# A change to a kernel

A Trainium2 kernel in Tile. Each change is traced through the code before it is run; then its result is given, and at the end why.

## The inputs

From the reference program:

~~~python
D_MODEL = 1024
BATCH = 1
SEQ = 1024
DEPTH = 1
CHUNK = 64
Q_BLOCK = 128
EPS = 1e-6
POOL_WIDTH = D_MODEL // 4
POOL_WINDOWS = (2, 4, 8, 16)
POOL_GROUPS = len(POOL_WINDOWS)
POOL_GROUP = POOL_WIDTH // POOL_GROUPS
GLA_WIDTH = D_MODEL // 4
GLA_HEADS = 4
GLA_HEAD_DIM = GLA_WIDTH // GLA_HEADS
GLA_GATE_RANK = 16
GLA_TAU = 16.0
FOX_WIDTH = D_MODEL - POOL_WIDTH - GLA_WIDTH
FOX_HEAD_DIM = 64
FOX_HEADS = FOX_WIDTH // FOX_HEAD_DIM
D_FF = ((-(-8 * D_MODEL // 3)) + 255) // 256 * 256
IN_SIZES = (POOL_WIDTH,
            GLA_WIDTH, GLA_WIDTH, GLA_WIDTH, GLA_WIDTH,
            GLA_GATE_RANK,
            FOX_WIDTH, FOX_WIDTH, FOX_WIDTH,
            FOX_HEADS)
IN_WIDTH = sum(IN_SIZES)
N_MIXERS = 3
PLE_DIM = 256
MLA_HEADS = 16
MLA_Q_LORA = 384
MLA_KV_LORA = 256
MLA_NOPE = 64
MLA_ROPE = 32
MLA_V = 64
MLA_WIDTH = MLA_HEADS * MLA_V
MLA_IN = MLA_Q_LORA + MLA_KV_LORA + MLA_ROPE + MLA_WIDTH
ROPE_THETA = 10000.0
CONV_WIDTH = 3
CONV_DIM = D_MODEL
def setup_inputs(seed=0):
    out = dict(first_inputs(seed))
    for name, value in second_inputs(seed + 1).items():
        if name != "x":
            out[name + "_2"] = value
    return out
def setup_inputs(seed=0):
    import zlib
    import numpy as np
    out = dict(_drawn_inputs(seed))
    spreads = {}
    factors = {'ln1': 3.611,
     'b_a': 4.171,
     'gla_gn': 8.0,
     'ln2': 4.472,
     'ln_f': 2.897,
     'norm_g_2': 8.0,
     'mla_q_norm_2': 8.0,
     'mla_kv_norm_2': 8.0,
     'p_2': 4.55,
     'ple_proj_2': 4.549,
     'ple_gate_2': 8.0}
    for name, (base, spread) in spreads.items():
        noise = np.random.default_rng([zlib.crc32(name.encode()), seed]).standard_normal(out[name].shape)
        drawn = base * np.exp(spread * noise) if base else spread * noise
        out[name] = __import__('jax').numpy.asarray(drawn.astype(out[name].dtype))
    for name, factor in factors.items():
        out[name] = (out[name] * factor).astype(out[name].dtype)
    return out
~~~

## The kernel

This version passes the check below. Parts that the changes do not touch are left out, as marked.

~~~python
from contextlib import ExitStack
import numpy as np
import concourse.bass as bass
import concourse.tile as tile
from concourse import mybir
from concourse.masks import make_identity
F32 = mybir.dt.float32
F32R = mybir.dt.float32r
I32 = mybir.dt.int32
AF = mybir.ActivationFunctionType
ALU = mybir.AluOpType
AX = mybir.AxisListType
PSUM = bass.MemoryType.PSUM
DRAM = bass.MemoryType.DRAM
P = 128
T = 1024
D = 1024
EPS = 1e-6
NEG = -1.0e30
SCALE = float(np.float32(96 ** -0.5))
def f(ap):
    return ap.bitcast(F32)
class K:
# ... lines 24 to 26 left out
    def pool(self, name, bufs=1, space=None, side=None):
        kw = {}
        if space is not None:
            kw["space"] = space
        else:
            if side:
                kw["side"] = side
        if space is not DRAM:
            kw["reuse_waits"] = "tile"
        return self.tc.tile_pool(name=name, bufs=bufs, **kw)
    def dump(self, name, ap, dst=None):
        if name in self.dbg:
            d = self.dbg[name]
            self.nc.sync.dma_start(d if dst is None else dst(d), ap)
    def split(self, hi, lo, src, scale=None):
        nc = self.nc
        if scale is None:
            nc.scalar.copy(hi, src)
            nc.vector.tensor_tensor(lo, src, f(hi), ALU.subtract)
        else:
            nc.scalar.activation(hi, src, AF.Copy, scale=scale)
            nc.vector.scalar_tensor_tensor(lo, src, scale, f(hi), ALU.mult, ALU.subtract)
    def mm3(self, ps, lh, ll, rh, rl, first, last):
        mm = self.nc.tensor.matmul
        mm(ps, lh, rh, start=first, stop=False)
        mm(ps, lh, rl, start=False, stop=False)
        mm(ps, ll, rh, start=False, stop=last)
# ... lines 54 to 61 left out
    def to_T(self, h, tb, hi, lo, pp, tag="tp"):
# ... lines 63 to 69 left out
    def t16(self):
        return [self.big.tile([P, 8, 512], F32R, tag="t16", name="t16") for _ in range(4)]
    def load_w(self, src, n, pool, hi_tag="whi", lo_tag="wlo", st_tag="wst", bufs=None):
# ... lines 73 to 75 left out
        kw = {} if bufs is None else {"bufs": bufs}
        hi = pool.tile([P, n], F32R, tag=hi_tag, name="whi", **kw)
        lo = pool.tile([P, n], F32R, tag=lo_tag, name="wlo", **kw)
        self.split(hi, lo, st[:, :n])
        return hi, lo
    def run(self):
        with ExitStack() as ctx:
# ... lines 83 to 86 left out
            else:
                self.v_cm.close()
# ... lines 89 to 95 left out
            else:
                self.big_cm.close()
    def consts(self, ctx):
        nc = self.nc
        cp = ctx.enter_context(self.pool("cp"))
        self.cp = cp
        self.dp = ctx.enter_context(self.pool("dp", space=DRAM))
        self.sm = ctx.enter_context(self.pool("sm", bufs=4))
        self.open_big()
        self.stage = ctx.enter_context(self.pool("stage", bufs=2))
# ... lines 106 to 130 left out
    def phase0(self):
        nc, I = self.nc, self.I
        dp = self.dp
        hT = self.t16()
        self.hi, self.lo = [hT[0], hT[2]], [hT[1], hT[3]]
        hi, lo = self.hi, self.lo
# ... lines 137 to 140 left out
        with ExitStack() as ctx:
            wp = ctx.enter_context(self.pool("w0", bufs=2))
            pm = ctx.enter_context(self.pool("pm", bufs=5, space=PSUM))
            pt = ctx.enter_context(self.pool("pt", bufs=3, space=PSUM))
            gp = ctx.enter_context(self.pool("graw"))
            gv = gp.tile([P, 8, 256], F32, tag="gv", name="gv")
            sg = gp.tile([P, 8, 256], F32, tag="sg", name="sg")
# ... lines 148 to 156 stand in the diff
                    st = self.stage.tile([P, 1024], F32, tag="wst", name="wst")[:, :m * n]
                    nc.sync.dma_start(st, I[f"win_m{u}"][:, k0 * n:(k0 + m) * n])
# ... lines 159 to 170 stand in the diff
                xs = []
                def load_x(tb):
                    x = xp.tile([P, 1024], F32, tag="x", name="x", bufs=4)
                    nc.sync.dma_start(x, I["x"][tb * P:(tb + 1) * P, :])
                    xs.append(x)
                load_x(0)
                g1 = self.bcast(xp, "ln1", 1024)
                w0 = unit_w(tw, 0, 272)
                load_x(1)
                for tb in range(8):
# ... lines 181 to 186 left out
                    self.to_T(h, tb, hi, lo, pt)
                    if tb == 1:
                        w1 = unit_w(tw, 1, 264)
                    if tb == 3:
                        self.load_consts()
                for tb in range(8):
                    ps = unit(w0, 272, tb)
                    nc.scalar.copy(gv[:, tb, :], ps[:, :256])
                    nc.vector.tensor_copy(ex[:, tb, 0:16], ps[:, 256:272])
                    ps = unit(w1, 264, tb)
# ... lines 197 to 201 left out
            def fetch():
                if order:
                    ready.append((order[0], self.load_w(I["win_s"][order.pop(0)], 1024, wp)))
            def proj(blk):
                if not ready:
                    fetch()
                n, w = ready.pop(0)
                assert n == blk
                fetch()
                whi, wlo = [t.rearrange("p (a b) -> p a b", b=P) for t in w]
                for c in range(2):
                    ps = pm.tile([P, 512], F32, tag="mm", name="mm")
                    for kb in range(8):
                        self.mm3(ps, whi[:, kb, :], wlo[:, kb, :], hi[c][:, kb, :], lo[c][:, kb, :],
                                 kb == 0, kb == 7)
                    yield c, ps
            def fox_block(n):
                p, j = n // 2, n % 2
                for c, ps in proj(6 + n):
                    th = wp.tile([P, 512], F32R, tag="fh", name="fh")
                    tl = wp.tile([P, 512], F32R, tag="fl", name="fl")
                    self.split(th, tl, ps, 0.125 if j == 0 else None)
                    nc.sync.dma_start(f(self.qk_s[p][2 * j])[:, c * 512:c * 512 + 512], f(th))
                    nc.sync.dma_start(f(self.qk_s[p][2 * j + 1])[:, c * 512:c * 512 + 512], f(tl))
            with ExitStack() as c2:
                ga = c2.enter_context(self.pool("ga"))
                pl = c2.enter_context(self.pool("pl"))
# ... lines 229 to 233 left out
                for c in range(2):
                    ps = pt.tile([P, 4, P], F32, tag="tp", name="tps")
                    for k in range(4):
                        nc.tensor.transpose(ps[:72, k, :], ex[:, 4 * c + k, :], self.ident)
                    cs = slice(c * 512, c * 512 + 512)
                    nc.vector.tensor_copy(alow[:, cs], ps[0:16].rearrange("p a b -> p (a b)"))
                    nc.scalar.copy(ff[:, cs], ps[64:72].rearrange("p a b -> p (a b)"))
                with self.pool("gl") as gl:
                    G = self.gla_consts(gl, gmask)
                    las = [self.gla_decay(gl, b, w_a_up, pm, alow) for b in range(2)]
                    qk = []
                    for b in range(2):
# ... lines 246 to 251 left out
                        qk.append((q, k))
# ... lines 253 to 255 left out
                    for b in range(2):
# ... lines 257 to 260 left out
                        us.append(u)
# ... lines 262 to 264 left out
                    for n, st in enumerate(steps):
                        if isinstance(st, int):
                            fox_block(st)
                        else:
                            next(st, None)
                        if n in (1, 4):
                            self.pool_mix(pl, wp, pm, n // 4, us[n // 4], wpool)
# ... lines 272 to 287 stand in the diff
        nc.scalar.activation(e, e, AF.Exp, scale=-1.0)
        nc.scalar.activation(e, e, AF.Ln, bias=1.0)
        nc.vector.scalar_tensor_tensor(out, x, 0.0, e, ALU.min, ALU.subtract)
    def fox_gate(self, gl, ff):
# ... lines 292 to 301 left out
        self.split(fh, fl, F)
# ... lines 303 to 313 left out
    def gla_decay(self, gl, b, w_a_up, pm, alow):
# ... lines 315 to 317 left out
        for c in range(2):
            ps = pm.tile([P, 512], F32, tag="mm", name="mm")
# ... lines 320 to 323 left out
    def gla(self, gl, G, b, q, k, la, pt, gv, sg):
# ... lines 325 to 327 left out
        cb = slice(b * P, (b + 1) * P)
# ... lines 329 to 348 left out
        for hh in range(2):
            r = slice(hh * 64, hh * 64 + 64)
            at.append(gl.tile([P, 8, P], F32, tag="ge", name="at", bufs=2))
            nc.gpsimd.memset(at[hh], 0.0)
            for g in range(2):
                pa = pt.tile([P, 4, P], F32, tag="tp", name="pa")
                for j in range(4):
                    ts = slice((g * 4 + j) * P, (g * 4 + j + 1) * P)
                    nc.tensor.matmul(pa[:, j, :], ki[r, ts], qi[r, ts], start=True, stop=True)
# ... lines 358 to 362 left out
            ps = pt.tile([P, 4, P], F32, tag="tp", name="tps")
# ... lines 364 to 368 left out
        S = []
        for t in ("gqi", "gki"):
            S.append(gl.tile([P, 8, P], F32, tag=t, name="gS"))
            nc.gpsimd.memset(S[-1], 0.0)
        for g in range(2):
            pk = [pt.tile([P, 4, P], F32, tag="tp", name="pk") for _ in range(2)]
# ... lines 375 to 389 left out
        mh = gl.tile([P, T], F32R, tag="la", name="mh", bufs=2)
        ml = gl.tile([P, T], F32R, tag="bc", name="ml")
        os = []
        for g in range(2):
            gs = slice(g * 4, g * 4 + 4)
            po = pt.tile([P, 4, P], F32, tag="tp", name="po")
            for j in range(4):
                tb = g * 4 + j
                for hh in range(2):
                    hs = slice(hh * 64, hh * 64 + 64)
                    nc.tensor.matmul(po[:, j, hs], at[hh][:, tb, :], gv[:, tb, b * P + hh * 64:b * P + hh * 64 + 64],
                                     start=(hh == 0), stop=False, skip_group_check=True)
# ... lines 402 to 421 left out
            os.append(o)
        yield
        for g in range(2):
            o = os[g]
            ps = pt.tile([P, 4, P], F32, tag="tp", name="tps")
            for j in range(4):
                nc.tensor.transpose(ps[:, j, :], o[:, j, :], self.ident)
            cs = slice(g * 512, g * 512 + 512)
            self.split(mh[:, cs], ml[:, cs], ps.rearrange("p a b -> p (a b)"))
        nc.scalar.dma_start(f(self.mix_s[2 + b][0]), f(mh))
        nc.scalar.dma_start(f(self.mix_s[2 + b][1]), f(ml))
        yield
    def pool_mix(self, gl, wp, pm, b, u, wpool):
        nc = self.nc
        s = gl.tile([P, 16 + T], F32, tag="ps", name="ps")
        s2 = gl.tile([P, 16 + T], F32, tag="ps2", name="ps2")
        def add(o, a, c, w, r=slice(0, P)):
# ... lines 439 to 441 left out
        lo_, up = slice(0, 64), slice(64, P)
# ... lines 443 to 458 left out
        self.split(wh, wl, wpool[:, b, :])
        for c in range(2):
            cs = slice(c * 512, c * 512 + 512)
            dh = wp.tile([P, 512], F32R, tag="fh", name="pdh")
            dl = wp.tile([P, 512], F32R, tag="fl", name="pdl")
            self.split(dh, dl, u[:, 16 + c * 512:16 + c * 512 + 512])
            ps = pm.tile([P, 512], F32, tag="mm", name="mm")
            self.mm3(ps, wh, wl, dh, dl, True, True)
            mh = wp.tile([P, 512], F32R, tag="fh", name="pmh")
            ml = wp.tile([P, 512], F32R, tag="fl", name="pml")
# ... lines 469 to 475 stand in the diff
            if h < len(heads) and h not in H:
                H[h] = heads[h]()
            return H.get(h)
        def logits(h, u):
            qk, V, og, r0, l, done = head(h)
            S = pp.tile([P, 1024], F32, tag="S", name="S", bufs=2)
            res = []
            for i in u:
                n = (i + 1) * P
                o = 512 * (i % 2) if len(u) == 2 else P if i == 4 else 0
                qk(i, S, o)
# ... lines 487 to 493 stand in the diff
            Pt = ap.tile([P, 1024], F32, tag="P", name="P", bufs=lead + 1)
            for i, (S, m, l) in zip(u, res):
                o = 512 * (i % 2) if len(u) == 2 else 0
                nc.scalar.activation(Pt[:, o:o + (i + 1) * P], S, AF.Exp, bias=m, accum_out=l)
            probs[h, u] = Pt
        def pv_tiles(h, g):
            if (h, g) not in tiles:
                tiles[h, g] = [(ap.tile([P, 8, P], F32R, tag="pth", name="pth", bufs=npt),
                                ap.tile([P, 8, P], F32R, tag="ptl", name="ptl", bufs=npt))
                               for _ in range((2 * g + 5) // 4)]
            return tiles[h, g]
        def turn(h, u):
            g = u[0] // 2
            tt = pv_tiles(h, g)
            Pt = probs.pop((h, u))
            last = 2 * g + 1
            if len(u) == 2:
                blk = [(i, j) for j in range(last + 1) for i in u if j <= i]
            else:
                blk = [(u[0], j) for j in range(u[0] + 1)]
            for b0 in range(0, len(blk), 4):
                bl = blk[b0:b0 + 4]
                ps = pp.tile([P, 4, P], F32, tag="tp", name="tps", bufs=4)
# ... lines 517 to 520 left out
                if len(u) == 2:
                    th, tl = tt[0]
                    self.split(th[:, b0:b0 + w, :], tl[:, b0:b0 + w, :], ps[:, :w, :])
                else:
# ... lines 525 to 527 left out
                    w2 = w - 1 if bl[-1][1] == last else w
                    if w2:
                        v = [t.rearrange("p (a b) c -> p a b c", b=2)[:, :w2, x, :] for t in (th, tl)]
                        self.split(v[0], v[1], ps[:, :w2, :])
                    if w2 < w:
                        self.split(th[:, 2 * w2, :], tl[:, 2 * w2, :], ps[:, w2, :])
        def values(h, g):
            qk, V, og, r0, l, done = H[h]
            t_ = tiles.pop((h, g))
            O = pp.tile([P, 512], F32, tag="tp", name="O", bufs=4)[:, :256]
            last = 2 * g + 1
            for j in range(last + 1):
                c = slice(P, 256) if j == last else slice(0, 256)
                s = slice(2 * (j % 4), 2 * (j % 4) + (1 if j == last else 2))
                v = V(j)
                for k in range(2):
                    nc.tensor.matmul(O[:, c], v, t_[j // 4][k][:, s, :].rearrange("p a b -> p (a b)"),
                                     start=(j == 0 and k == 0), stop=(j == last and k == 1))
            t = ap.tile([64, 256], F32, tag="ot", name="ot", bufs=1)
            nc.scalar.copy(t, O[64:P, :])
            nc.vector.tensor_tensor(og()[r0:r0 + 64, g * 256:(g + 1) * 256], O[0:64, :], t, ALU.add)
            if g == 3 and done is not None:
                done()
        units = [(h, u) for h in range(len(heads)) for u in ((0, 1), (2, 3), (4,), (5,), (6,), (7,))]
# ... lines 552 to 561 stand in the diff
                    values(h, u[-1] // 2)
    def spans(self, n, o):
        e = 512 - o % 512
        return [(0, min(n, e))] + ([(e, n)] if n > e else [])
    def recip_rows(self, ap, pp, l, name):
# ... lines 567 to 569 left out
        ps = pp.tile([P, 4, P], F32, tag="tp", name="tps", bufs=4)
# ... lines 571 to 575 left out
        rb = ap.tile([P, T], F32, tag="rb", name="rb", bufs=1)
        for a in range(2):
            nc.sync.dma_start(rb[a * 64:(a + 1) * 64, :], d[a:a + 1, :].to_broadcast([64, T]))
        return rb
    def recip_psum(self, ap, pp, l):
# ... lines 581 to 583 left out
        rw = ap.tile([P, T], F32, tag="rb", name="rw", bufs=1)
        rv = rw.rearrange("p (i a b) -> p a i b", a=2, b=64)
        for a in range(2):
            nc.vector.tensor_copy(rv[:, a], rl[:, a, :].rearrange("p (a b) -> p a b", b=1).to_broadcast([P, 8, 64]))
        ps = pp.tile([P, 1024], F32, tag="S", name="S", bufs=2)
        for i in range(8):
            nc.tensor.matmul(ps[:, i * P:(i + 1) * P], rw[:, i * P:(i + 1) * P], self.ident, start=True, stop=True)
# ... lines 591 to 599 stand in the diff
                    nc.sync.dma_start(f(self.ml[c])[:, k, :], f(self.mix_s[k][1])[:, c * 512:c * 512 + 512])
        with ExitStack() as ctx:
            ap = ctx.enter_context(self.pool("fa", bufs=2))
            pp = ctx.enter_context(self.pool("fps", space=PSUM))
            pairs = {}
            def head(h):
                p, hh = h // 2, h % 2
                if hh == 0:
                    pairs[p] = (ap.tile([P, T], F32, tag="og", name="og"),
                                self.sm.tile([P, 2, 8], F32, tag="l", name="l", bufs=2))
                og, l = pairs[p]
                qh_s, ql_s, kh_s, kl_s = [f(t) for t in self.qk_s[p]]
                r = slice(hh * 64, hh * 64 + 64)
                Q1 = ap.tile([P, T], F32R, tag="Q1", name="Q1")
                K1 = ap.tile([P, T], F32R, tag="K1", name="K1")
                Q2 = ap.tile([68, T], F32R, tag="Q2", name="Q2")
                K2 = ap.tile([68, T], F32R, tag="K2", name="K2")
                for dst, src in ((Q1[0:64], qh_s[r]), (Q1[64:P], qh_s[r]), (K1[0:64], kh_s[r]),
                                 (K1[64:P], kl_s[r]), (Q2[0:64], ql_s[r]), (K2[0:64], kh_s[r]),
                                 (Q2[64:68], f(self.aq_s)[h]), (K2[64:68], f(self.ak_s)[h])):
                    self.last = nc.sync.dma_start(f(dst), src)
                def qk(i, S, o):
                    n = (i + 1) * P
                    qs = slice(i * P, n)
                    for a, b in self.spans(n, o):
                        diag = b == n
                        nc.tensor.matmul(S[:, o + a:o + b], Q1[:, qs], K1[:, a:b], start=True, stop=False)
                        nc.tensor.matmul(S[:, o + a:o + b], Q2[:, qs], K2[:, a:b], start=False, stop=not diag)
                        if diag:
                            nc.tensor.matmul(S[:, o + i * P:o + n], self.identr, self.cmask, start=False, stop=True)
                def done():
                    if p < 3:
                        rb = self.recip_rows(ap, pp, l, f"frl{p}")
# ... lines 633 to 651 stand in the diff
            self.dump("mixl", f(self.ml[c]).rearrange("p a b -> p (a b)"), lambda d: d[c])
    def norm_T(self, x, g, pool, tb, hi, lo, pp, keep=None):
        nc = self.nc
        h = pool.tile([P, D], F32, tag="h", name="h", bufs=1) if keep is None else keep
        if keep is None:
# ... lines 657 to 660 left out
        if g is None:
# ... lines 662 to 664 left out
        if hi is not None:
            self.to_T(h, tb, hi, lo, pp)
    def token_major(self, pm, lh, ll, wh, wl, tb, sl, ks):
        c, o = tb // 4, (tb % 4) * P
        ps = pm.tile([P, 512], F32, tag="mm", name="mm")
        for k in ks:
            self.mm3(ps, lh[c][:, k, o:o + P], ll[c][:, k, o:o + P], wh[k][:, sl], wl[k][:, sl],
                     k == ks[0], k == ks[-1])
# ... lines 673 to 678 left out
    def fetch(self):
        if self.order:
            w = self.load_w(self.order.pop(0), 1024, self.wg)
            self.ready.append([t.rearrange("p (a b) -> p a b", b=P) for t in w])
    def feature_major(self, w, hi, lo, c):
        ps = self.pm.tile([P, 512], F32, tag="mm", name="mm")
        for kb in range(8):
            self.mm3(ps, w[0][:, kb, :], w[1][:, kb, :], hi[c][:, kb, :], lo[c][:, kb, :], kb == 0, kb == 7)
        return ps
    def by_k(self, tiles, lh, ll, wh, wl):
        pss = [self.pm.tile([P, 512], F32, tag="mm", name="mm") for _ in tiles]
        for k in range(8):
            for ps, (tb, sl) in zip(pss, tiles):
                c, o = tb // 4, (tb % 4) * P
                self.mm3(ps, lh[c][:, k, o:o + P], ll[c][:, k, o:o + P], wh[k][:, sl], wl[k][:, sl],
                         k == 0, k == 7)
        return pss
    def proj_o(self):
        nc, I = self.nc, self.I
        self.xz_cm = ExitStack()
        self.xp = self.xz_cm.enter_context(self.pool("x1"))
        x1 = self.x1 = self.xz()
        self.mm_cm = ExitStack()
        pm = self.pm = self.mm_cm.enter_context(self.pool("pm2", bufs=6, space=PSUM))
        pt = self.pt = self.mm_cm.enter_context(self.pool("pt2", bufs=2, space=PSUM))
        self.wg_cm = ExitStack()
        self.wg = self.wg_cm.enter_context(self.pool("wg", bufs=2, side="right"))
# ... lines 706 to 709 left out
        mh, ml = self.mh, self.ml
        halves = [slice(0, 512), slice(512, 1024)]
        with ExitStack() as ctx:
            wp = ctx.enter_context(self.pool("wo"))
            slots = [[wp.tile([P, D], F32R, tag=f"w{n}{j}", name=f"wo{n}{j}") for j in range(2)] for n in range(8)]
            w = [slots[n] for n in (7, 6, 0, 1, 2, 3, 4, 5)]
            for k in range(8):
                st = self.stage.tile([P, 1024], F32, tag="wst", name="wst")
                nc.sync.dma_start(st, I["w_o"][k])
                self.split(w[k][0], w[k][1], st)
# ... lines 720 to 727 left out
            def out(tb):
                for sl in halves:
                    add(tb, sl, self.token_major(pm, mh, ml, wh, wl, tb, sl, range(8)))
# ... lines 731 to 734 left out
            def turn(*tbs):
                for tb in tbs:
                    if tb % 4 == 0:
                        h2h.append(self.big.tile([P, 8, 512], F32R, tag="t16", name="t16"))
                        h2l.append(self.big.tile([P, 8, 512], F32R, tag="t16", name="t16"))
                    self.to_T(h.pop(tb), tb, h2h, h2l, pt)
            first = [(tb, sl) for tb in range(3) for sl in halves]
# ... lines 742 to 776 left out
    def mlp(self):
        nc, I, pm = self.nc, self.I, self.pm
        x1 = self.x1
        hi, lo = self.h2
        groups = [range(0, 2)] + [range(n, n + 4) for n in range(2, 22, 4)]
        with ExitStack() as ctx:
            wd = ctx.enter_context(self.pool("wd", bufs=4))
            ap = ctx.enter_context(self.pool("aT", bufs=4))
            tp = ctx.enter_context(self.pool("mt", bufs=3))
            hp = ctx.enter_context(self.pool("hp", bufs=1))
            for gi, fs in enumerate(groups):
                ah, al, dh, dl = {}, {}, {}, {}
                last = gi == len(groups) - 1
                for fb in fs:
# ... lines 791 to 796 left out
                    def up(c, ps):
                        cs = slice(c * 512, c * 512 + 512)
# ... lines 799 to 814 left out
                if last and self.upto > 3:
# ... lines 816 to 821 left out
                    hs = {}
# ... lines 823 to 839 left out
                for tb in range(8):
                    ts = slice(tb * P, tb * P + P)
                    for e in range(2):
                        sl = slice(e * 512, e * 512 + 512)
                        ps = pm.tile([P, 512], F32, tag="mm", name="mm")
# ... lines 845 to 864 left out
    def rope_tables(self):
# ... lines 866 to 874 left out
        V = nc.vector
# ... lines 876 to 907 left out
    def latent(self, pm, tag_kw, w, k0, n, c):
        ps = pm.tile([P, 512], F32, **{"tag": "mm", "name": "mm", **tag_kw})
        cs = slice(c * 512, c * 512 + 512)
        for k in range(n):
            ks = slice(k * P, k * P + P)
            self.mm3(ps, w[0][:, ks], w[1][:, ks], self.cqh[:, k0 + k, cs], self.cql[:, k0 + k, cs],
                     k == 0, k == n - 1)
        return ps
    def mla(self):
        nc, I, pm, pt = self.nc, self.I, self.pm, self.pt
        hi, lo = self.h3
# ... lines 919 to 921 left out
        cqh = self.cqh = cq.tile([P, 5, T], F32R, tag="cqh", name="cqh")
        cql = self.cql = cq.tile([P, 5, T], F32R, tag="cql", name="cql")
# ... lines 924 to 930 left out
        def unit_w(pool, name, n):
            w = [pool.tile([P, 8, n], F32R, tag=t, name=t) for t in (name + "h", name + "l")]
            step = 1024 // n
            for k0 in range(0, 8, step):
                m = min(step, 8 - k0)
                st = self.stage.tile([P, 1024], F32, tag="wst", name="wst")[:, :m * n]
                sv = st.rearrange("p (a b) -> p a b", b=n)
                nc.sync.dma_start(sv, I[name][:, k0:k0 + m, :])
                self.split(w[0][:, k0:k0 + m, :], w[1][:, k0:k0 + m, :], sv)
            return w
        def unit(w, n, tb):
            c, o = tb // 4, (tb % 4) * P
            ps = pm.tile([P, 512], F32, tag="mm", name="mm")
            for kb in range(8):
                self.mm3(ps[:, :n], hi[c][:, kb, o:o + P], lo[c][:, kb, o:o + P],
                         w[0][:, kb, :], w[1][:, kb, :], kb == 0, kb == 7)
            return ps
        def turn(u, tb, k0, n):
            ts = slice(tb * P, tb * P + P)
            ps = pt.tile([P, 4, P], F32, tag="tp", name="tps")
            for k in range(n):
                nc.tensor.transpose(ps[:, k, :], u[:, k * P:(k + 1) * P], self.ident)
            self.split(cqh[:, k0:k0 + n, ts], cql[:, k0:k0 + n, ts], ps[:, :n, :])
        def latents(um, w, n, d, g, k0, keep=None):
            late = None
            for tb in range(8):
                ps = unit(w, n, tb)
# ... lines 958 to 960 left out
                if keep is not None:
                    nc.vector.tensor_copy(keep[:, tb, :], ps[:, d:n])
                if late is not None:
                    turn(*late)
                late = u, tb, k0, d // P
            turn(*late)
        rot_cm = ExitStack()
        rot = rot_cm.enter_context(self.pool("rot"))
        ct, st = [rot.tile([P, T], F32, tag=t, name=t) for t in ("ct", "st")]
        with self.pool("um0", bufs=3) as um, self.pool("uw0") as up:
            gq = um.tile([P, 384], F32, tag="gq", name="gq", bufs=1)
            w = self.ready.pop(0), self.ready.pop(0)
            for p in range(2):
                gate(p, w[p], 0)
            w0 = unit_w(up, "mla_u0", 384)
# ... lines 976 to 985 left out
        rot_cm.close()
        ctx = self.ctx3 = ExitStack()
        fp = ctx.enter_context(self.pool("lf", bufs=1))
        weights = {}
        def weight(p):
            weights[p] = (self.load_w(I["w_q_n"][p], 384, fp, "wqh", "wql"),
                          self.load_w(I["w_k"][p], 256, fp, "wkh", "wkl"))
        tq = [fp.tile([P, T], F32R, tag=t, name=t) for t in ("tqh", "tql", "tkh", "tkl")]
        with ExitStack() as c2:
            up = c2.enter_context(self.pool("uw1"))
            w1 = unit_w(up, "mla_u1", 288)
            gates(4)
            gates(5)
            weight(0)
            gates(6)
            gates(7)
            self.wg_cm.close()
            um = c2.enter_context(self.pool("um1", bufs=3))
# ... lines 1004 to 1006 left out
            nc.sync.dma_start(gk, I["kv_norm"].to_broadcast([P, 256]))
            latents(um, w1, 288, 256, gk, 3, kr)
        self.big_cm.close()
        kp = ctx.enter_context(self.pool("kp"))
# ... lines 1011 to 1039 stand in the diff
        x1, x2 = kr[:, :, 0:16], kr[:, :, 16:32]
        ct, st_ = self.ck
        for o_, a, b, op in ((kx[:, :, 0:16], ct, st_, ALU.subtract), (kx[:, :, 16:32], st_, ct, ALU.add)):
# ... lines 1043 to 1050 stand in the diff
                nc.tensor.transpose(ps[:32, k, :], kx[:, c * 4 + k, :], self.ident)
            cs = slice(c * 512, c * 512 + 512)
            pv = ps[:32].rearrange("p a b -> p (a b)")
            for i in range(2):
                self.split(Kh[i][64:96, cs], Kl[i][64:96, cs], pv)
        km = self.stage.tile([P, 1024], F32, tag="wst", name="km")[:8, :]
# ... lines 1057 to 1082 stand in the diff
                    pair(p)
                tt, Vt, l, ogs = pairs[p]
                Qh = ap.tile([104, T], F32R, tag="Qh", name="Qh")
                Ql = ap.tile([96, T], F32R, tag="Ql", name="Ql")
                nc.sync.dma_start(f(Qh)[64:104, :], f(self.qr_s)[0, h])
                nc.sync.dma_start(f(Ql)[64:96, :], f(self.qr_s)[1, h, 0:32])
# ... lines 1089 to 1097 stand in the diff
                    return ogs[0]
                def qk(i, S, o):
                    n = (i + 1) * P
                    qs = slice(i * P, n)
                    for a, b in self.spans(n, o):
                        mm, So = nc.tensor.matmul, S[:, o + a:o + b]
                        mm(So, Qh[:, qs], kh[:, a:b], start=True, stop=False)
                        mm(So, Qh[:96, qs], kl[:, a:b], start=False, stop=False)
                        mm(So, Ql[:, qs], kh[:96, a:b], start=False, stop=True)
                def done():
                    if p < 7:
                        rb = self.recip_rows(ap, pp, l, f"mrl{p}")
                        nc.gpsimd.tensor_tensor(og(), og(), rb, ALU.mult)
                        nc.gpsimd.tensor_tensor(self.zs[p], self.zs[p], og(), ALU.mult)
                    else:
                        rb = self.recip_psum(ap, pp, l)
                        for c in range(2):
                            cs = slice(c * 512, c * 512 + 512)
# ... lines 1116 to 1122 stand in the diff
            w = [self.load_w(I["w_q_r"][2 * g + j], 384, rp, f"wq{j}h", f"wq{j}l", bufs=1) for j in range(2)]
            for c in range(2):
                cs = slice(c * 512, c * 512 + 512)
                a1, b1, a2, b2 = [rp.tile([P, 512], F32, tag=n, name=n, bufs=1) for n in ("a1", "b1", "a2", "b2")]
                between(2 * g + c)
                ps = self.latent(self.pm, {}, w[0], 0, 3, c)
                nc.vector.tensor_tensor(a1, ps, ct[:, cs], ALU.mult)
                nc.vector.tensor_tensor(b1, ps, st[:, cs], ALU.mult)
                ps = self.latent(self.pm, {}, w[1], 0, 3, c)
                nc.vector.tensor_tensor(a2, ps, st[:, cs], ALU.mult)
                nc.vector.tensor_tensor(b2, ps, ct[:, cs], ALU.mult)
                nc.gpsimd.tensor_tensor(a1, a1, a2, ALU.subtract)
                nc.gpsimd.tensor_tensor(b1, b1, b2, ALU.add)
                for r0, x in ((0, a1), (16, b1)):
                    th = rp.tile([P, 512], F32R, tag="rh", name="rh")
                    tl = rp.tile([P, 512], F32R, tag="rl", name="rl")
                    self.split(th, tl, x)
                    for j, y in ((0, th), (1, tl)):
                        nc.scalar.dma_start(f(self.qr_s)[j, g * 8:g * 8 + 8, r0:r0 + 16, cs], f(y))
    def tail(self):
        nc, I, zs = self.nc, self.I, self.zs
        self.ctx3.close()
        self.cq_cm.close()
        self.open_big()
        halves = [slice(0, 512), slice(512, 1024)]
        with ExitStack() as ctx:
            tp = ctx.enter_context(self.pool("tl"))
            wp = ctx.enter_context(self.pool("w4"))
            pm = self.pm = ctx.enter_context(self.pool("pm4", bufs=6, space=PSUM))
            pt = ctx.enter_context(self.pool("pt4", bufs=2, space=PSUM))
            def weights(name):
                w = []
                for k, n in enumerate((3, 4, 5, 0, 1, 2, 6, 7)):
                    w.append(self.load_w(I[name][k], D, wp, f"w{n}h", f"w{n}l"))
                return [a[0] for a in w], [a[1] for a in w]
            def t4(n):
                return tp.tile([P, D], F32, tag=("t2h", "t2l", "t3h")[n], name=f"t{n}")
            self.ple_s = self.dp.tile([8, P, D], F32, tag="ples", name="ples")
            pT = [self.load_w(I["pT"][k], D, tp, f"t{2 + k}h", f"t{2 + k}l") for k in range(2)]
            o = self.t16()
            oh, ol = [o[0], o[2]], [o[1], o[3]]
            for e, sl in enumerate(halves):
                pw = [self.load_w(I["ple_proj"][k][:, sl], 512, tp, f"t{k}h", f"t{k}l") for k in range(2)]
                for tb in range(8):
                    ts = slice(tb * P, tb * P + P)
                    ps = pm.tile([P, 512], F32, tag="mm", name="mm")
                    for k in range(2):
                        self.mm3(ps, pT[k][0][:, ts], pT[k][1][:, ts], pw[k][0], pw[k][1], k == 0, k == 1)
                    t = tp.tile([P, 512], F32, tag="po", name="po", bufs=4)
# ... lines 1172 to 1176 left out
            wh, wl = weights("w_out")
            for c in range(2):
                for p in range(8):
                    self.split(oh[c][:, p, :], ol[c][:, p, :], zs[p][:, c * 512:c * 512 + 512])
# ... lines 1181 to 1183 left out
            h, hh, hl = {}, [], []
# ... lines 1185 to 1191 left out
            def turn(*tbs):
                for tb in tbs:
                    if tb % 4 == 0:
                        hh.append(self.big.tile([P, 8, 512], F32R, tag="t16", name="t16"))
                        hl.append(self.big.tile([P, 8, 512], F32R, tag="t16", name="t16"))
# ... lines 1197 to 1214 left out
            else:
# ... lines 1216 to 1228 left out
                def last(tb):
# ... lines 1230 to 1259 left out
def blocks(w, cols):
    kb = w.shape[0] // P
# ... lines 1262 to 1334 left out
def kernel(**inputs):
# ... lines 1336 to 1339 left out
    for name, a in prep(inputs).items():
        arrays[f"in_{name}_dram"] = a
        I[name] = nc.dram_tensor(f"in_{name}_dram", a.shape, mybir.dt.from_np(a.dtype), kind="ExternalInput").ap()
# ... lines 1343 to 1347 left out
~~~

## The check

Each version is built for the chip and then run in the instruction-level simulator with its race detector on. The run must end, and the outputs must be finite and agree with the reference within bounds. A version can fail by a data race, a semaphore race, a deadlock, NaN or inf, wrong values, a read of memory that it has not written, or a refusal by the build. The simulator fills memory that was never written with NaN and refuses most reads of bytes that still belong to an earlier tile. Tile gives a tile its slot at its first write; tiles of one tag take their slots in the order in which the code first writes them, while other ready work may be reordered; a deadlock over slots is found when the kernel is built.

## Change 1, to the kernel above

~~~diff
--- before.py
+++ after.py
@@ -148,9 +148,9 @@
             ff = gp.tile([8, T], F32, tag="ff", name="ff")
             ex = gp.tile([P, 8, 72], F32, tag="ex", name="ex")
             nc.gpsimd.memset(ex, 0.0)
-            def unit_w(tw, u, n):
-                whi = tw.tile([P, 8, 272], F32R, tag="twh", name="twh")
-                wlo = tw.tile([P, 8, 272], F32R, tag="twl", name="twl")
+            def unit_w(tw, u, n, w=272):
+                whi = tw.tile([P, 8, w], F32R, tag="twh", name="twh")
+                wlo = tw.tile([P, 8, w], F32R, tag="twl", name="twl")
                 step = 1024 // n
                 for k0 in range(0, 8, step):
                     m = min(step, 8 - k0)
@@ -159,12 +159,7 @@
                     self.split(whi[:, k0:k0 + m, :n], wlo[:, k0:k0 + m, :n], st.rearrange("p (a b) -> p a b", b=n))
                 return whi, wlo
             def unit(w, n, tb):
-                c, o = tb // 4, (tb % 4) * P
-                ps = pm.tile([P, 512], F32, tag="mm", name="mm")
-                for kb in range(8):
-                    self.mm3(ps[:, :n], hi[c][:, kb, o:o + P], lo[c][:, kb, o:o + P],
-                             w[0][:, kb, :n], w[1][:, kb, :n], kb == 0, kb == 7)
-                return ps
+                return self.in_unit(pm, "mm", 5, w, n, tb)
             with ExitStack() as c2:
                 xp = c2.enter_context(self.pool("xp", bufs=2))
                 tw = c2.enter_context(self.pool("tw", bufs=2))
@@ -272,16 +267,26 @@
             self.v_cm = ExitStack()
             vp = self.v_cm.enter_context(self.pool("fv", side="right"))
             self.V = vp.tile([P, 8, 8, P], F32R, tag="V", name="V")
-            with self.pool("tw2", bufs=2) as tw:
-                for u in range(2):
-                    w = unit_w(tw, 2 + u, 256)
-                    for tb in range(8):
-                        ps = unit(w, 256, tb)
-                        pv = ps[:, :256].rearrange("p (a b) -> p a b", b=64)
-                        self.split(self.V[:, tb, 4 * u:4 * u + 4, 0:64], self.V[:, tb, 4 * u:4 * u + 4, 64:128], pv)
+            self.vw_cm = ExitStack()
+            vw = self.vw_cm.enter_context(self.pool("vw", side="right"))
+            with self.pool("tw2") as tw:
+                w = unit_w(tw, 2, 256, 256)
+                self.vw = unit_w(vw, 3, 256, 256)
+                for tb in range(8):
+                    self.fox_v(0, tb, unit(w, 256, tb))
                 with self.pool("fg") as fg:
                     self.fox_gate(fg, ff)
-        self.dump("V", f(self.V).rearrange("p a b c -> p (a b c)"))
+    def in_unit(self, pp, tag, bufs, w, n, tb):
+        c, o = tb // 4, (tb % 4) * P
+        ps = pp.tile([P, 512], F32, tag=tag, name="mm", bufs=bufs)
+        for kb in range(8):
+            self.mm3(ps[:, :n], self.hi[c][:, kb, o:o + P], self.lo[c][:, kb, o:o + P],
+                     w[0][:, kb, :n], w[1][:, kb, :n], kb == 0, kb == 7)
+        return ps
+    def fox_v(self, u, tb, ps):
+        pv = ps[:, :256].rearrange("p (a b) -> p a b", b=64)
+        hs = slice(4 * u, 4 * u + 4)
+        self.split(self.V[:, tb, hs, 0:64], self.V[:, tb, hs, 64:128], pv)
     def log_sigmoid(self, x, e, out):
         nc = self.nc
         nc.scalar.activation(e, x, AF.Abs)
@@ -469,7 +474,7 @@
             self.split(mh, ml, ps, self.pool_scale[:, b:b + 1])
             nc.scalar.dma_start(f(self.mix_s[b][0])[:, cs], f(mh))
             nc.scalar.dma_start(f(self.mix_s[b][1])[:, cs], f(ml))
-    def attend(self, ap, pp, heads, npt, lead=2, vlag=1, ntp=2):
+    def attend(self, ap, pp, heads, npt, fill=None, lead=2, vlag=1):
         nc = self.nc
         H, tiles, probs = {}, {}, {}
         def head(h):
@@ -487,7 +492,7 @@
                 m = self.sm.tile([P, 1], F32, tag="m", name="m", bufs=8)
                 nc.vector.tensor_reduce(m, S[:, o:o + n], axis=AX.X, op=ALU.max, negate=True)
                 res.append((S[:, o:o + n], m, l[:, i:i + 1]))
-            if u[-1] == 4:
+            if u[-1] == 6:
                 head(h + 1)
             return res
         def expo(h, u, res):
@@ -552,10 +557,11 @@
         for n in range(len(units) + lead + vlag):
             if n < len(units):
                 e = logits(*units[n])
+                if fill is not None:
+                    fill(n // 6, n % 6)
+                expo(*units[n], e)
             if 0 <= n - lead < len(units):
                 turn(*units[n - lead])
-            if n < len(units):
-                expo(*units[n], e)
             if 0 <= n - lead - vlag < len(units):
                 h, u = units[n - lead - vlag]
                 if u[-1] % 2:
@@ -591,9 +597,10 @@
         return ps
     def fox(self):
         nc = self.nc
-        mx = self.t16()
-        self.mh, self.ml = [mx[0], mx[2]], [mx[1], mx[3]]
+        late = []
         def mixes():
+            mx = self.t16()
+            self.mh, self.ml = [mx[0], mx[2]], [mx[1], mx[3]]
             for k in range(4):
                 for c in range(2):
                     nc.sync.dma_start(f(self.mh[c])[:, k, :], f(self.mix_s[k][0])[:, c * 512:c * 512 + 512])
@@ -633,19 +640,29 @@
                         nc.gpsimd.tensor_tensor(og, og, rb, ALU.mult)
                     else:
                         rb = self.recip_psum(ap, pp, l)
-                    for c in range(2):
-                        if p == 3:
+                    def out():
+                        for c in range(2):
                             cs = slice(c * 512, c * 512 + 512)
-                            nc.vector.tensor_tensor(og[:, cs], og[:, cs], rb[:, cs], ALU.mult)
-                        self.split(self.mh[c][:, 4 + p, :], self.ml[c][:, 4 + p, :], og[:, c * 512:c * 512 + 512])
+                            if p == 3:
+                                nc.vector.tensor_tensor(og[:, cs], og[:, cs], rb[:, cs], ALU.mult)
+                            self.split(self.mh[c][:, 4 + p, :], self.ml[c][:, 4 + p, :], og[:, cs])
+                    if p == 0:
+                        late.append(out)
+                    else:
+                        out()
                 return qk, (lambda j: self.V[:, j, h, :]), (lambda: og), hh * 64, l[:, hh, :], done if hh else None
-            def first(h):
-                r = head(h)
-                if h == 1:
+            def fill(h, k):
+                n = 6 * h + k
+                if n < 24 and n % 3 == 1:
+                    tb = n // 3
+                    self.fox_v(1, tb, self.in_unit(pp, "tp", 4, self.vw, 256, tb))
+                if n == 24:
                     with self.tc.issue_after(self.last.ins):
                         mixes()
-                return r
-            self.attend(ap, pp, [(lambda h=h: first(h)) for h in range(8)], 3)
+                    for o in late:
+                        o()
+            self.attend(ap, pp, [(lambda h=h: head(h)) for h in range(8)], 3, fill)
+        self.vw_cm.close()
         self.v_cm.close()
         for c in range(2):
             self.dump("mixh", f(self.mh[c]).rearrange("p a b -> p (a b)"), lambda d: d[c])
@@ -1011,29 +1028,26 @@
         Kh = [kp.tile([104, T], F32R, tag=f"Kh{i}", name=f"Kh{i}") for i in range(2)]
         Kl = [kp.tile([96, T], F32R, tag=f"Kl{i}", name=f"Kl{i}") for i in range(2)]
         ap = ctx.enter_context(self.pool("la", bufs=2))
-        def project(p, q, pm, kw):
-            for c in range(2):
-                cs = slice(c * 512, c * 512 + 512)
-                if q:
-                    self.split(tq[0][:, cs], tq[1][:, cs], self.latent(pm, kw, weights[p][0], 0, 3, c), SCALE)
-                else:
-                    self.split(tq[2][:, cs], tq[3][:, cs], self.latent(pm, kw, weights[p][1], 3, 2, c))
+        def project(p, q, c, pm, kw):
+            cs = slice(c * 512, c * 512 + 512)
+            if q:
+                self.split(tq[0][:, cs], tq[1][:, cs], self.latent(pm, kw, weights[p][0], 0, 3, c), SCALE)
+            else:
+                self.split(tq[2][:, cs], tq[3][:, cs], self.latent(pm, kw, weights[p][1], 3, 2, c))
         def load_v(p):
             return self.load_w(I["w_v"][p // 2], 512, ap, "wvh", "wvl", bufs=1)
-        def values(p, w, pm, kw):
-            vh, vl = w
-            Vt = [ap.tile([P, 8, 2, P], F32R, tag="Vt", name="Vt", bufs=3) for _ in range(2)]
-            for tb in range(8):
-                ts = slice(tb * P, tb * P + P)
-                ps = pm.tile([P, 512], F32, **{"tag": "mm", "name": "mm", **kw})
-                for k in range(2):
-                    ks = slice(k * 256, k * 256 + 256)
-                    self.mm3(ps[:, :256], cqh[:, 3 + k, ts], cql[:, 3 + k, ts], vh[:, ks], vl[:, ks],
-                             k == 0, k == 1)
-                pv = ps[:, :256].rearrange("p (a b) -> p a b", b=64)
-                for a in range(2):
-                    self.split(Vt[a][:, tb, :, 0:64], Vt[a][:, tb, :, 64:P], pv[:, 2 * a:2 * a + 2, :])
-            return Vt
+        def value_tiles():
+            return [ap.tile([P, 8, 2, P], F32R, tag="Vt", name="Vt", bufs=3) for _ in range(2)]
+        def values(Vt, tb, w, pm, kw):
+            ts = slice(tb * P, tb * P + P)
+            ps = pm.tile([P, 512], F32, **{"tag": "mm", "name": "mm", **kw})
+            for k in range(2):
+                ks = slice(k * 256, k * 256 + 256)
+                self.mm3(ps[:, :256], cqh[:, 3 + k, ts], cql[:, 3 + k, ts], w[0][:, ks], w[1][:, ks],
+                         k == 0, k == 1)
+            pv = ps[:, :256].rearrange("p (a b) -> p a b", b=64)
+            for a in range(2):
+                self.split(Vt[a][:, tb, :, 0:64], Vt[a][:, tb, :, 64:P], pv[:, 2 * a:2 * a + 2, :])
         wv = load_v(0)
         kx = kst[:, 256:512].rearrange("p (a b) -> p a b", b=32)
         ky = kst[:, 512:640].rearrange("p (a b) -> p a b", b=16)
@@ -1043,8 +1057,8 @@
             nc.gpsimd.tensor_tensor(o_, x1, a, ALU.mult)
             nc.gpsimd.tensor_tensor(ky, x2, b, ALU.mult)
             nc.gpsimd.tensor_tensor(o_, o_, ky, op)
-        project(0, True, pm, {})
-        project(0, False, pm, {})
+        for n in range(4):
+            project(0, n < 2, n % 2, pm, {})
         for c in range(2):
             ps = pt.tile([P, 4, P], F32, tag="tp", name="tps")
             for k in range(4):
@@ -1057,26 +1071,32 @@
         nc.sync.dma_start(km, I["kmask"])
         for i in range(2):
             nc.scalar.copy(Kh[i][96:104, :], km)
-        Vt0 = values(0, wv, pm, {})
+        Vt0 = value_tiles()
+        for tb in range(8):
+            values(Vt0, tb, wv, pm, {})
         self.mm_cm.close()
         with ExitStack() as c2:
             pp = c2.enter_context(self.pool("lps", space=PSUM))
             pairs, one = {}, {"tag": "tp", "bufs": 4}
             def pair(p):
-                if p > 0:
-                    project(p, True, pp, one)
-                    project(p, False, pp, one)
-                    if p % 2 == 0:
-                        pairs["V"] = values(p, pairs.pop("wv"), pp, one)
-                else:
+                if p == 0:
                     pairs["V"] = Vt0
+                elif p % 2 == 0:
+                    pairs["V"] = pairs["next"]
                 l = self.sm.tile([P, 2, 8], F32, tag="l", name="l", bufs=2)
                 pairs[p] = tq, pairs["V"][p % 2], l, []
-            def ahead(p):
-                if p < 8:
-                    weight(p)
-                    if p % 2 == 0:
-                        pairs["wv"] = load_v(p)
+            def fill(h, k):
+                p = h // 2 + 1
+                if p > 7:
+                    return
+                if h % 2 and k < 4:
+                    project(p, k // 2 == 0, k % 2, pp, one)
+                if p % 2 == 0:
+                    n = h % 2 * 6 + k
+                    if n == 3:
+                        pairs["next"] = value_tiles()
+                    for tb in {3: (0, 1), 4: (2,), 5: (3,), 10: (4, 5), 11: (6, 7)}.get(n, ()):
+                        values(pairs["next"], tb, pairs["wv"], pp, one)
             def head(h):
                 p, hh = h // 2, h % 2
                 if hh == 0:
@@ -1089,9 +1109,11 @@
                 kh, kl = Kh[hh], Kl[hh]
                 for dst, src in zip((Qh, Ql, kh, kl), tt):
                     last = nc.sync.dma_start(f(dst)[0:64, :], f(src)[hh * 64:hh * 64 + 64, :])
-                if hh == 1:
-                    with self.tc.issue_after(last.ins):
-                        ahead(p + 1)
+                with self.tc.issue_after(last.ins):
+                    if hh == 1 and p < 7:
+                        weight(p + 1)
+                    if hh == 0 and p % 2 and p < 7:
+                        pairs["wv"] = load_v(p + 1)
                 def og():
                     if not ogs:
                         ogs.append(ap.tile([P, T], F32, tag="og", name="og"))
@@ -1116,7 +1138,7 @@
                             nc.gpsimd.tensor_tensor(self.zs[p][:, cs], self.zs[p][:, cs], og()[:, cs], ALU.mult)
                             nc.vector.tensor_tensor(self.zs[p][:, cs], self.zs[p][:, cs], rb[:, cs], ALU.mult)
                 return qk, (lambda j: Vt[:, j, hh, :]), og, hh * 64, l[:, hh, :], done if hh else None
-            self.attend(ap, pp, [(lambda h=h: head(h)) for h in range(16)], 2)
+            self.attend(ap, pp, [(lambda h=h: head(h)) for h in range(16)], 2, fill)
     def rope_q(self, rp, ct, st, between):
         nc, I = self.nc, self.I
         for g in range(2):
~~~

### Trace

1. The diff in order.
- `unit_w` gains width `w=272`; tags `twh`/`twl`.
- `unit` becomes `in_unit(pm, "mm", 5, ...)`, reading `self.hi/self.lo`.
- V phase: new right-side pool `vw`, `tw2` with one buffer, only u=0 of `self.V` filled; the dump is removed.
- `attend`: `fill` added, `ntp` dropped, `head(h + 1)` moved to `u[-1] == 6`, `expo` moved ahead of `turn`.
- `fox`: `t16()` moved into `mixes()`, called at n=24; pair 0's `out` deferred; V half 1 made in `fill` on tag `tp`.
- `mla`: `project` per c, `values` per tb, `value_tiles` on tag `Vt`, `weight`/`load_v` moved inside `head`, work spread by `fill`.

2. `unit_w`. Units 0 and 1 keep 272. For n=256, step=4, so k0=0,4 with m=4 and `st` is 1024 wide; `whi[:, k0:k0+4, :256]` fits `[P, 8, 256]`. `tw2` with one buffer holds one unit and `vw` the other. Closed.

3. `in_unit`. `self.hi, self.lo = [hT[0], hT[2]], [hT[1], hT[3]]` is set in phase0 before any call. In phase0 the tag is `mm` with 5 buffers, equal to `pm`. In fox the tag is `tp` with 4: a `[P,512]` F32 tile is one bank, S is 2×2 banks, total 4+4=8 banks. Fits.

4. Is V half 1 complete before it is read? `n < 24 and n % 3 == 1` gives n=1,4,...,22 and `tb = n // 3` = 0..7, all eight blocks. They write `V[:, tb, 4:8, :]`. Head h reads `V[:, j, h, :]`, so heads 0 to 3 read only half 0, written in phase0. Head 4 has units 24..29 and its first `values` comes at unit 25 plus lag 3, n=28. The last write is traced at n=22. Ordered by data dependency.

5. hi/lo lifetime against the mixes. The `t16` tiles are first rewritten by the DMAs of `mixes()` in `fill(4, 0)`, n=24. The last `in_unit` read is traced at n=22, so all four old tiles can be released without anything later. `self.last` is then head 4's last load, because `head(4)` is called at unit (3,(6,)), n=22. The edge makes the mix DMAs follow that load on SP; that load waits for head 2's Q/K readers, which end at n=17. No cycle forms.

6. Does anyone touch `self.mh` before n=24? Pair p finishes at unit 12p+11, plus 3: n=14, 26, 38, 50. Only pair 0 is early, and it goes to `late`, run after `mixes()`. Pair 1 at n=26 writes `[:, 5, :]`, disjoint from k=0..3 of the DMAs. Together `4 + p` covers 4..7.

7. Is og of pair 0 still held? `og` has 2 buffers. The `tile()` for pair 2 is called at n=22, before the late read at n=24, which looks like a premature reuse. The slot is given at first write, `values(4, 0)` at n=28, and the late reader is traced before it. Its closure uses `og` and, only for p==3, `rb`. Closed.

8. Space in fox. The `fa` pool: og 8192, Q1/K1 16384, Q2/K2 16384, P 3×4096=12288, pth/ptl 24576, ot 1024, rb 4096: 82944 bytes. big 65536, V 32768, vw 16384, stage 8192. Total 205824, against about 208 KiB, leaving about 7,000 for `cp`, `sm` and the small rows; those lines are left out. The passing tail gives a bound: big 65536, w4 65536, eight `zs` tiles 32768, t2/t3 16384, t0/t1 8192, po 8192, stage 8192 = 204800, and any norm rows add to that. So `cp`+`sm` fit in about 8,000 there, probably with less. The remaining doubt is about 1 KiB and leans to fitting. At the end of phase0, tw2 went from 34816 to 16384 plus 16384 for vw, a decrease. `vw` is opened after `fv` on the right and closed before it.

9. `attend` order. At trip n, `expo(n)` writes Pt n while n-1 and n-2 are unread; Pt n-3 was consumed by `turn` at trip n-1. Three live, `bufs=lead + 1` = 3. S: n is written by `logits(n)`, and S n-1 was read by `expo(n-1)`; 2 buffers suffice. `m` has at most 2 live of 8. Head h+1 is fetched at n=6h+4; its Q/K slots belonged to head h-1, last read at 6h-1. `l` for pair p+1 is first written at 12p+12, and pair p-1's is read at 12p+2. The `fill` tiles on `tp` are consumed by their own split, leaving no held slot. A hidden use of the dropped `ntp` cannot be checked; the printed `tp` tiles use literal 4.

10. `mla` weights. `head(1)` at n=4 issues `weight(1)`; `fill(1, 0..3)` at n=6..9 reads it in `project(1, q, c)`: k=0,1 give q with c=0,1, k=2,3 give k with c=0,1. Generally `weight(p+1)` is at 12p+4 and the last reader of `weights[p]` at 12p-3, so the single buffer is free. The last is `weight(7)` at n=76, read at 78..81. h=14,15 give p=8 and return.

11. Is `tq` overwritten too early? `head(2p+1)` loads it at 12p+4; `project(p+1)` writes at 12p+6..9; `head(2p+2)` reads at 12p+10. In the code's order the read for pair p precedes the write and the write precedes the next read. The middle trip p=3 gives 40, 42..45, 46. Closed.

12. `Vt`, 3 slots. Vt0 holds two. Group 2 starts at h=2, k=3, n=15, and both its tiles are first written with tb=0. The first takes the third slot, the second needs Vt0[0], whose last reader is head 1's `values` at n=14. One trip of margin, enough. Group 4: n=39; Vt0[1] was released at 26 and the pair 2 tile is last read at 38. Group 6: n=63, with last read of pair 4 at 62. So no slot wait on later work.

13. Vt contents: the dictionary yields tb 0,1,2,3 at n=15,16,17 and 4,5,6,7 at 22,23. `pair(2)` takes `pairs["next"]` at n=22, before blocks 4..7 exist, but it takes only the tiles. The first `values(4, 0)` is at n=28. `self.split` writes both halves of each tile.

14. `wv`: `head(2)` at n=10 loads `w_v[1]` before its first read at n=15; it is last read at n=23. `head(6)` at n=34 loads `w_v[2]`, `head(10)` `w_v[3]`. The initial `load_v(0)` is consumed by Vt0. `issue_after` blocks that hold no instruction add no edge. The operands are the same types as before: matmuls to PSUM, ScalarE and VectorE splits with one PSUM input, no GpSimd on PSUM.

15. Weighing. No data or slot fault appears. The riskiest new access is the second `Vt` tile at n=15, closed by head 1's last `values` at n=14 through `lead + vlag` = 3; next is the V half, closed by 22 < 28. What remains is the fox space total, bounded but not fully formed, and the hidden lines for `ntp`. The forecast is a pass.

Verdict before the run: it passes the check (chance of passing: 88 in 100).

### Result

The version passed the check.

## Why change 1 passed

A near version read memory that it had not written, or went out of bounds:

~~~text
RuntimeError: Attempt to read data for sbuf tensor t16_3667 (id: 399) accessed memory that's potentially conflicting with
  - t16_78 (line 71, 
~~~

From that version to this one:

~~~diff
--- before.py
+++ after.py
@@ -647,5 +647,5 @@
                                 nc.vector.tensor_tensor(og[:, cs], og[:, cs], rb[:, cs], ALU.mult)
                             self.split(self.mh[c][:, 4 + p, :], self.ml[c][:, 4 + p, :], og[:, cs])
-                    if p < 2:
+                    if p == 0:
                         late.append(out)
                     else:
~~~

The place most easily broken is the deferral of `out`. The tiles `self.mh` and `self.ml` exist only once `mixes()` runs in `fill`, at `n == 24`, and `for o in late: o()` runs once, right after it.

Pair p finishes with the last `values` of head 2p+1, in trip 12p+14: 14, 26, 38, 50. Only pair 0 comes before trip 24. `if p == 0: late.append(out)` therefore defers exactly that pair, and the others reach `else: out()` with the tiles in place.

The near version had `if p < 2:`. Pair 1's `out` was then appended in trip 26, two trips after the only drain, and never ran, so block `4 + p` = 5 of `mh` and `ml` was never written. The message fits: a read of `t16_3667` touched bytes still belonging to `t16_78`, both of tag `t16`. The reader is likely `proj_o`, and `t16_78` likely a phase 0 tile; the message names neither.

The deciding rule, that for most reads every byte read must have been written under the new tile, comes from the check and the message; the trip counts come from the code.

On a chip. No chip run of this version is shown, and a pass in the simulator leaves that open.

The trace in hindsight. The forecast was right, and step 6 decided it: "n=14, 26, 38, 50. Only pair 0 is early".

Step 4 is false: "its first `values` comes at unit 25 plus lag 3, n=28". Unit 24 is (0, 1), whose `u[-1] % 2` is 1, so `values(4, 0)` comes in trip 24+3 = 27. Step 7 ("`values(4, 0)` at n=28"), step 13 ("is at n=28") and step 15 ("22 < 28") repeat it. Trips 22, 23 and 24 still precede 27, so their conclusions stand.

Step 8 rested on left-out lines for `cp`, `sm` and the small rows; its sum of 205824 recounts, and the pass settles that doubt. Step 9's doubt about a hidden use of `ntp` is settled too.

To carry over. When work is deferred into a list that is drained once at a fixed loop trip, compute the trip in which each item is appended and confirm that every one comes before the drain, and that every item not deferred comes after its target tiles exist.
